# Two-layer block: forgetting attention, then an RWKV-7 style recurrent layer

A Trainium2 kernel in Tile, and a series of changes to it. Each change is traced through the code, then its result is given.

The kernel runs an attention layer and then a recurrent layer over 512 tokens of width 2048, held as 16 tiles of 128 channels. Large products split both operands into a high and a low float32r part, and `mm3` accumulates three matmuls per 128-row slice in a PSUM bank. In the second layer Python generators are resumed by `Flow` on a clock that `InOrder` advances with every matmul, and the order in which they issue becomes the order of the `pe`, `dve` and `act` queues through `issue_after`. Tile supplies semaphores and slots; the counters in `free` and the times in `rings` hold a generator back before it issues work that needs a buffer still in use. Intermediates such as `kTd`, `mxd` and `svd` pass between phases through DRAM tiles.

## The inputs

The reference program's inputs, by name, type and shape:

~~~text
x: float32 [1, 512, 2048]
c: float32 [1, 2048]
norm_w: float32 [2, 2048]
w_mod: float32 [2, 2048, 6144]
b_mod: float32 [2, 6144]
fox_w_in: float32 [1, 2048, 8224]
fox_b_f: float32 [1, 32]
fox_q_norm_w: float32 [1, 64]
fox_k_norm_w: float32 [1, 64]
fox_w_out: float32 [1, 2048, 2048]
rwkv_mu: float32 [1, 6, 2048]
rwkv_w_in: float32 [1, 4, 2048, 2048]
rwkv_w0: float32 [1, 2048]
rwkv_w1: float32 [1, 2048, 96]
rwkv_w2: float32 [1, 96, 2048]
rwkv_a0: float32 [1, 2048]
rwkv_a1: float32 [1, 2048, 96]
rwkv_a2: float32 [1, 96, 2048]
rwkv_v0: float32 [1, 2048]
rwkv_v1: float32 [1, 2048, 64]
rwkv_v2: float32 [1, 64, 2048]
rwkv_k_k: float32 [1, 2048]
rwkv_k_a: float32 [1, 2048]
rwkv_r_k: float32 [1, 32, 64]
rwkv_lnx_w: float32 [1, 2048]
rwkv_lnx_b: float32 [1, 2048]
rwkv_w_out: float32 [1, 2048, 2048]
~~~

## The kernel

This version passes the check below. Parts that the changes do not touch are left out, as marked.

~~~python
from contextlib import ExitStack, contextmanager
from heapq import heappop, heappush
import numpy as np
import concourse.bass as bass
import concourse.tile as tile
from concourse import mybir
from concourse.masks import make_identity
F = mybir.dt.float32
R = mybir.dt.float32r
AF = mybir.ActivationFunctionType
OP = mybir.AluOpType
AX = mybir.AxisListType
PSUM = bass.MemoryType.PSUM
DRAM = bass.MemoryType.DRAM
P = 128
T = 512
D = 2048
KT = D // P
WK = 4
H = 32
DH = 64
C = 64
NCH = T // C
NJ, UC = 4, 2
NG, NU = KT // NJ, NCH // UC
LW, LA_, LV = 96, 96, 64
NS0 = 32 + 5 * P
NS1 = 6 * P
NL = LW + LA_ + LV
EDEC = float(np.exp(-0.5))
LN2 = float(np.log(2.0))
V_NW, V_BM, V_MU = 0, 2, 8
V_W0, V_A0, V_V0, V_KK, V_KA, V_RK, V_LW, V_LB = 14, 15, 16, 17, 18, 19, 20, 21
V_C = 22
NV = 23
def wtiles(w):
    n = w.shape[1] // P
    return np.ascontiguousarray(w.reshape(KT, P, n, P).transpose(2, 1, 0, 3))
def lay(x, c, norm_w, w_mod, b_mod, fox_w_in, fox_b_f, fox_q_norm_w, fox_k_norm_w,
# ... lines 40 to 55 left out
    o["wst1"] = ac(rwkv_w_in[0, 1][:, :NS1].reshape(KT, P, NS1))
    o["lora"] = ac(np.concatenate([rwkv_w1[0], rwkv_a1[0], rwkv_v1[0]], 1).reshape(KT, P, NL))
    o["wr"], o["wk1"], o["wv1"], o["wz1"] = (wtiles(rwkv_w_in[0, i]) for i in range(4))
    o["wo1"] = wtiles(rwkv_w_out[0])
    o["w2"], o["a2"], o["v2"] = rwkv_w2[0], rwkv_a2[0], rwkv_v2[0]
    rows = [norm_w, b_mod.reshape(6, D), rwkv_mu[0], rwkv_w0, rwkv_a0, rwkv_v0, rwkv_k_k,
            rwkv_k_a, rwkv_r_k.reshape(1, D), rwkv_lnx_w, rwkv_lnx_b, c]
    o["vecs"] = ac(np.concatenate(rows, 0).reshape(NV, KT, P).transpose(2, 0, 1))
    o["qkw"] = ac(np.stack([np.tile(fox_q_norm_w[0], 2), np.tile(fox_k_norm_w[0], 2)], 1))
    o["bf"] = ac(fox_b_f.T)
    return {k: ac(v, dtype=np.float32) for k, v in o.items()}
class InOrder:
    def __init__(self, tc, engine):
        self.tc, self.engine, self.on, self.last, self.clock = tc, engine, False, None, None
    def __getattr__(self, name):
        f = getattr(self.engine, name)
        def issue(*a, **k):
            with ExitStack() as s:
                if self.on and self.last is not None:
                    s.enter_context(self.tc.issue_after(self.last.ins))
                self.last = f(*a, **k)
            if self.clock and name in ("matmul", "transpose"):
                o, n = a[0], 1
                for d in o.shape[1:]:
                    n *= d
                w = o.shape[0] if a[1].shape[0] > 64 else o.shape[0] * a[1].shape[0] / P
                self.clock.t += (1 if a[2].dtype == R else 4) * n * w / P / 2400
            return self.last
        return issue
    @contextmanager
    def behind(self):
        on, self.on = self.on, True
        yield
        self.on = on
class Flow:
    def __init__(self):
        self.t, self.n, self.heap = 0, 0, []
    def start(self, at, task):
        self.n += 1
        heappush(self.heap, (at, self.n, task))
    def run(self):
        while self.heap and self.heap[0][0] <= self.t:
            at, _, task = heappop(self.heap)
            d = next(task, None)
            if d is not None:
                self.start(max(at, self.t - 0.8) + d, task)
    def drain(self):
        while self.heap:
            self.t = max(self.t, self.heap[0][0])
            self.run()
def body(ctx, tc, a, out, dbg=None, stop=0):
# ... lines 107 to 110 left out
    cp = ctx.enter_context(tc.tile_pool(name="cp", bufs=1))
    wp = ctx.enter_context(tc.tile_pool(name="wp", bufs=4))
# ... lines 113 to 115 left out
    def act_pool(name, bufs):
        ast.close()
        cur["a"] = ast.enter_context(tc.tile_pool(name=name, bufs=bufs, side="right",
                                                   reuse_waits="tile"))
    pst = ExitStack()
    ctx.callback(pst.close)
    def psum(name, **tags):
        pst.close()
        cur["p"] = pst.enter_context(tc.tile_pool(name=name, bufs=1, space=PSUM,
                                                  reuse_waits="tile"))
        cur["t"] = tags
        assert sum(tags.values()) <= 8
    dr = ctx.enter_context(tc.tile_pool(name="dr", bufs=1, space=DRAM))
    def bank(tag, bufs=None):
        return cur["p"].tile([P, T], F, tag=tag, bufs=cur["t"][tag], name=tag)
    vecs = cp.tile([P, NV, KT], F, name="vecs")
    sp.dma_start(vecs, a["vecs"])
    qkw = cp.tile([P, 2], F, name="qkw")
    bf = cp.tile([32, 1], F, name="bf")
    ident = cp.tile([P, P], F, name="ident")
    make_identity(nc, ident)
    blk = cp.tile([P, P], F, name="blk")
# ... lines 138 to 140 left out
    onesD = cp.tile([P, P], F, name="onesD")
    pool.memset(onesD, 1.0 / D)
    eps = cp.tile([P, 1], F, name="eps")
    pool.memset(eps, 1e-6)
    one = cp.tile([P, 1], F, name="one")
# ... lines 146 to 148 left out
    qwn = cp.tile([P, 1], F, name="qwn")
    pool.tensor_scalar(qwn, qkw[:, 0:1], DH ** -0.5, None, op0=OP.mult)
    bsc = cp.tile([P, 2, KT], F, name="bsc")
    for l in range(2):
        pool.tensor_scalar(bsc[:, l, :], vecs[:, V_BM + 3 * l + 1, :], 1.0, None, op0=OP.add)
    mraw = cp.tile([P, 4, 2 * KT], F, name="mraw")
    shift = cp.tile([P, 2, KT], F, name="shift")
    scale = cp.tile([P, 2, KT], F, name="scale")
    gate = cp.tile([P, 2, KT], F, name="gate")
    lneps = cp.tile([P, 1], F, name="lneps")
    pool.memset(lneps, 64e-5)
    nfloor = cp.tile([P, 1], F, name="nfloor")
    pool.memset(nfloor, -2.0 ** 26 * 1e-24 / DH)
    floor = cp.tile([P, 1], F, name="floor")
    pool.memset(floor, 2.0 ** 26 * 1e-24 / DH)
    oka = cp.tile([P, KT], F, name="oka")
    pool.tensor_scalar(oka, vecs[:, V_KA, :], -1.0, 1.0, op0=OP.mult, op1=OP.add)
    omu = cp.tile([P, 3, KT], F, name="omu")
# ... lines 167 to 169 left out
    lnb = cp.tile([P, 1], F, name="lnb")
    pool.memset(lnb, 10.0 * LN2)
    center = cp.tile([P, P], F, name="center")
    pool.tensor_tensor(out=center, in0=ident, in1=blk, op=OP.subtract)
    blkr = cp.tile([P, P], R, name="blkr")
    centerr = cp.tile([P, P], R, name="centerr")
    vfT = dr.tile([KT, P, T], F, name="vfT")
    x1d = dr.tile([KT, P, T], F, name="x1d")
    qrow = dr.tile([4, H, T], F, name="qrow")
    krow = dr.tile([4, H, T], F, name="krow")
    h1d = dr.tile([KT, P, T + 1], F, name="h1d")
    atd = dr.tile([NG, P, NU, NJ, UC * C], F, name="atd")
    bkd = dr.tile([NG, P, NU, 2, NJ, UC * C], F, name="bkd")
    qtd = dr.tile([KT, P, NCH, C], F, name="qtd")
    mld = dr.tile([4, P, 32, 32], F, name="mld")
    qld = dr.tile([4, P, 32, 32], F, name="qld")
    kTd = dr.tile([KT, P, T], F, name="kTd")
    ipd = dr.tile([NG, P, NU, NJ, UC * C], F, name="ipd")
    aad = dr.tile([KT, P, T], F, name="aad")
    svd = dr.tile([KT, P, T], F, name="svd")
    rTd = dr.tile([NG, P, NU, NJ, UC * C], F, name="rTd")
    vvd = dr.tile([NG, P, NU, NJ, UC * C], F, name="vvd")
    vtd = dr.tile([NG, T, 2, NJ, DH], F, name="vtd")
    ypd = dr.tile([NG, P, NU, NJ, UC * C], F, name="ypd")
    gd = dr.tile([KT, P, T], F, name="gd")
    mxd = dr.tile([3, KT, P, T], F, name="mxd")
    ogd = dr.tile([KT, P, T], F, name="ogd")
    zrd = dr.tile([KT, P, T], F, name="zrd")
    def act_hi(hi, src):
        act.activation(hi, src, AF.Copy)
    def split(hi, lo, src):
        act_hi(hi, src)
        dve.tensor_tensor(out=lo, in0=src, in1=hi, op=OP.subtract)
    def new_act(k):
        hi = cur["a"].tile([P, T], R, tag="hi", name="hi")
        lo = cur["a"].tile([P, T], R, tag="lo", name="lo")
        return hi, lo
    def wload(src, nk, m, tag="", pool_=None, bufs=None):
        q = pool_ or wp
        raw = q.tile([P, nk, m], F, tag="raw" + tag, name="raw", bufs=bufs or (3 if q is wp else None))
        sp.dma_start(raw, src)
        hi = q.tile([P, nk, m], R, tag="whi" + tag, name="whi", bufs=bufs)
        lo = q.tile([P, nk, m], R, tag="wlo" + tag, name="wlo", bufs=bufs)
        split(hi, lo, raw)
        return hi, lo
    def mm3(o, w, k, x, first, last, m0=0, m1=P):
        wh, wl = w
        xh, xl = x
        pe.matmul(o, wh[:, k, m0:m1], xh, start=first, stop=False)
        pe.matmul(o, wl[:, k, m0:m1], xh, start=False, stop=False)
        pe.matmul(o, wh[:, k, m0:m1], xl, start=False, stop=last)
    def proj(src, A):
        o = bank("pj")
        for h in range(0, KT, WK):
            w = wload(src[:, h:h + WK, :], WK, P)
            for k in range(WK):
                mm3(o, w, k, A[h + k], h + k == 0, h + k == KT - 1)
        return o
    mdone = set()
    def mod_unit(mp, cb, l, part, t):
        for h in range(2):
            s = slice(h * D // 2, (h + 1) * D // 2)
            w = mp.tile([P, D // 2], F, tag="wm", name="wm", bufs=3)
# ... lines 233 to 246 left out
    def silu_c(mp):
        cb = mp.tile([P, D], F, name="cb", bufs=1)
        cs = mp.tile([P, KT], F, name="cs", bufs=1)
        i = act.activation(cs, vecs[:, V_C], AF.Silu)
        return cb, cs, i
    def table(name, after):
        with tc.issue_after(after.ins):
            i = act.preload_act_table_set(name)
        return tc.issue_after(i.ins)
    def rstd_of(q, src, e, ev, tag, refine=True, bufs=None):
        r = q.tile([P, T], F, tag=tag, name=tag, bufs=bufs)
        act.activation(r, src, AF.Ln, bias=e)
        act.activation(r, r, AF.Exp, scale=-0.5)
        if refine:
            u = q.tile([P, T], F, tag=tag + "u", name=tag + "u", bufs=1)
            dve.scalar_tensor_tensor(out=u, in0=src, scalar=ev, in1=r, op0=OP.add, op1=OP.mult)
            dve.scalar_tensor_tensor(out=u, in0=u, scalar=-0.5, in1=r, op0=OP.mult, op1=OP.mult)
            dve.scalar_tensor_tensor(out=r, in0=u, scalar=1.5, in1=r, op0=OP.add, op1=OP.mult)
        return r
    def load(q, src, tag, shape=(P, T), bufs=None):
        t = q.tile(list(shape), F, tag=tag, name=tag, bufs=bufs)
        sp.dma_start(t, src)
        return t
    freed, spent = set(), set()
    PLEAD = 4
    def backbone(fl, tiles, at, ready, ends, pairs=(), lead=6, pre=()):
# ... lines 273 to 287 left out
        def fetch(n):
            i, h = parts[n]
            raw = wp.tile([P, WK, P], F, tag="raw", name="raw", bufs=3)
# ... lines 291 to 294 left out
            hi = wp.tile([P, WK, P], R, tag="whi", name="whi")
            lo = wp.tile([P, WK, P], R, tag="wlo", name="wlo")
# ... lines 297 to 300 left out
        def ending(task, i):
            yield from task
            freed.add(i)
# ... lines 304 to 335 left out
    NZ = 9
    A = []
    act_pool("ap0", 16)
    psum("ps0", pj=2, ss=1, S=2, tr=2, pv=1)
    with ExitStack() as s0:
        lq = s0.enter_context(tc.tile_pool(name="lq", bufs=2, reuse_waits="tile"))
# ... lines 342 to 344 left out
        zq = zst.enter_context(tc.tile_pool(name="zs", bufs=1, side="right", reuse_waits="tile"))
        cbp = cst.enter_context(tc.tile_pool(name="cb", bufs=1, side="right", reuse_waits="tile"))
        zs = [zq.tile([P, T], F, name=f"zs{i}") for i in range(NZ)]
        with tc.tile_pool(name="st0", bufs=2, reuse_waits="tile") as q:
# ... lines 349 to 351 left out
            def xload(k):
                x = q.tile([P, T], F, tag=f"r{k}", name=f"x{k}", bufs=1)
                sp.dma_start(x, a["xT"][k])
                xs.append(x)
            def wm_load(n, parts=1):
                if n >= 2 * KT:
                    return
                w = q.tile([P, D], F, tag="wm", name="wm", bufs=3)
                m = D // parts
                for i in range(parts):
                    sp.dma_start(w[:, i * m:(i + 1) * m],
                                 a["wmodT"][0, (1 - n % 2) * KT + n // 2][:, i * m:(i + 1) * m])
                wms.append(w)
# ... lines 365 to 377 left out
            def w_load(k):
                if k < KT:
                    rws[k] = q.tile([P, 1, NS0], F, tag="raws", name="raw")
                    sp.dma_start(rws[k], a["wst0"][k:k + 1].rearrange("k p n -> p k n"))
            def w_hi(k):
                if k < KT:
                    hi = q.tile([P, 1, NS0], R, tag="whis", name="whi")
                    act_hi(hi, rws[k])
                    ws[k] = hi, q.tile([P, 1, NS0], R, tag="wlos", name="wlo")
            def operand(k):
                if k >= KT:
                    return
                xn = q.tile([P, T], F, tag="xn", name="xn")
# ... lines 391 to 403 left out
            def z_load(n):
                if n < len(zt):
                    j, g = zt[n]
                    zraw[n] = wp.tile([P, WK, P], F, tag="raw", name="raw", bufs=3)
                    sp.dma_start(zraw[n], a["wz"][j][:, g * WK:g * WK + WK, :])
            def z_split(n):
                if n < len(zt):
                    hi = wp.tile([P, WK, P], R, tag="whi", name="whi")
                    lo = wp.tile([P, WK, P], R, tag="wlo", name="wlo")
                    split(hi, lo, zraw.pop(n))
                    zw[n] = hi, lo
            def z_unit(n, i):
                j, g = zt[n]
                if i == 0:
                    zo[n] = bank("pj")
                mm3(zo[n], zw[n], i, A[g * WK + i], i == 0, i == WK - 1)
                if i == WK - 1:
                    zend.append(n)
            def zadds():
                while zend:
                    n = zend.pop(0)
                    j, g = zt[n]
                    if g == 0:
                        act.activation(zs[j], zo.pop(n), AF.Copy)
                    else:
                        dve.tensor_tensor(out=zs[j], in0=zs[j], in1=zo.pop(n), op=OP.add)
# ... lines 430 to 448 left out
            for k in range(KT):
                sq = q.tile([P, T], F, tag=("sq", "xn")[k % 2], name="sq")
# ... lines 451 to 462 left out
            rstd = q.tile([P, T], F, tag="rs0", name="rs0", bufs=1)
# ... lines 464 to 468 left out
            u = q.tile([P, T], F, tag="sq", name="rs0u")
# ... lines 470 to 530 left out
        q = sq0.enter_context(tc.tile_pool(name="at", bufs=2, reuse_waits="tile"))
        cmask = q.tile([P, T], F, name="cmask", bufs=1)
# ... lines 533 to 535 left out
        def until(i):
            while i is not None and i not in ends:
                yield 0.2
        def norm(j, i, o, e):
# ... lines 540 to 543 left out
            sq = q.tile([P, T], F, tag="sq", name="sq", bufs=1)
            act.activation(sq, o, AF.Square)
            yield 0.6
            h = q.tile([P, T], R, tag="sqh", name="h", bufs=1)
            l = q.tile([P, T], R, tag="sql", name="l", bufs=1)
# ... lines 549 to 556 left out
            r = q.tile([P, T], F, tag="rs", name="rs", bufs=1)
# ... lines 558 to 560 left out
            u = q.tile([P, T], F, tag="sq", name="rsu", bufs=1)
# ... lines 562 to 565 left out
            t = q.tile([P, T], F, tag="t", name="t")
# ... lines 567 to 572 left out
        HS = (slice(0, 64), slice(64, 128))
        OFF = [0, 1, 3, 6]
        def gates(fp):
            u, e, lf = (q.tile([P, T], F, tag="Sm", name=n, bufs=3)[0:32] for n in "uel")
# ... lines 577 to 584 left out
            on, cum = (q.tile([P, T], F, tag=f"pT{i}0", name="on", bufs=1)[0:32]
# ... lines 586 to 590 left out
            for i, (sg, row, r0) in enumerate(((1.0, qrow, 2), (-1.0, krow, 0))):
                hr = q.tile([P, T], R, tag=f"k1{i}", name="cr", bufs=1)[0:32]
                pr = q.tile([P, 10 * P], F, tag="pr", name="cs")
# ... lines 594 to 604 left out
        def score(qk, pr, i):
# ... lines 606 to 608 left out
            S = bank("S")
# ... lines 610 to 612 left out
            Sm = q.tile([P, T], F, tag="Sm", name="Sm", bufs=3)
            mx = q.tile([P, 3], F, tag="mx", name="mx", bufs=6)
# ... lines 615 to 622 left out
            rc = q.tile([P, 1], F, tag="rc", name="rc", bufs=4)
            dve.reciprocal(rc, mx[:, 2:3])
            pool.tensor_scalar(pi, pi, rc, 1.0, op0=OP.mult, op1=OP.mult)
        def pair(j):
# ... lines 627 to 629 left out
            qs, ks = (q.tile([68, 2, T], R, tag=n + "2", name=n + "2", bufs=1) for n in "qk")
# ... lines 631 to 633 left out
            for h in range(2):
                s, t = HS[h], HS[1 - h]
                q1, k1 = (q.tile([P, T], R, tag=f"{n}1{h}", name=n + "1", bufs=1)
# ... lines 637 to 652 left out
            for h in range(2):
                prs.append(q.tile([P, 10 * P], F, tag="pr", name="pr"))
# ... lines 655 to 662 left out
            for h in range(2):
                ts = []
                for b in range(4):
# ... lines 666 to 671 left out
                    t = q.tile([P, m], F, tag=f"pT{h}{b}", name="pT", bufs=1)
# ... lines 673 to 687 left out
            t = lq.tile([P, T], F, tag="og", name="og")
# ... lines 689 to 692 left out
        def values(j, o, e):
            yield from until(e)
            vT = q.tile([P, T], F, tag="vT", name="vT", bufs=1)
# ... lines 696 to 702 left out
            v = q.tile([P, 4, P], F, tag="vt", name="vt", bufs=3)
# ... lines 704 to 706 left out
        def first():
            t = lq.tile([P, T], F, tag="z", name="k0")
# ... lines 709 to 718 left out
        def zfin(j, o, e):
            yield from until(e)
            z = q.tile([P, T], F, tag="zt", name="zt", bufs=2)
            act.activation(z, o, AF.Copy)
            yield 0.6
            pool.tensor_tensor(out=zs[j], in0=zs[j], in1=z, op=OP.add)
            yield 1.5
            sp.dma_start(zrd[j], zs[j])
        def mods(us):
            for u in us:
                fl.start(fl.t, mod_unit(q, cb, *u))
                yield MOD
        def zed(j, o, e):
            z = lq.tile([P, T], F, tag="z", name="z")
# ... lines 733 to 764 left out
        def gatings():
# ... lines 766 to 771 left out
            xp.append(s0.enter_context(tc.tile_pool(name="x1", bufs=1)))
            gz.append(gst.enter_context(tc.tile_pool(name="gz", bufs=1, reuse_waits="tile")))
# ... lines 774 to 778 left out
        def halve(k, g):
            G.append(new_act(k))
            act_hi(G[k][0], g)
            yield 0.6
            dve.tensor_tensor(out=G[k][1], in0=g, in1=G[k][0], op=OP.subtract)
            ready.add((id(G), k))
        def gathering():
            for k in range(KT - 2):
                while k not in gdone or (id(A), k) not in spent:
                    yield 0.1
                fl.start(fl.t, halve(k, gs[k]))
                yield 0.3
        def output(j, o, e):
            xr = load(lq, a["xT"][j], "z")
            yield from until(e)
            x = xp[0].tile([P, T], F, name=f"x1{j}")
# ... lines 795 to 798 left out
            if j == 0:
                act.preload_act_table_set("natural_log_exp_and_others")
                acc.append(xp[0].tile([P, T], F, name="acc"))
                act.activation(acc[0], x, AF.Square)
            else:
                sq = lq.tile([P, T], F, tag="og", name="sq")
# ... lines 805 to 848 left out
        A = []
        ks = [bank(t) for t in ("pj", "pj", "x", "x", "S", "S")]
        with tc.tile_pool(name="st1", bufs=2, reuse_waits="tile") as q:
            rws, ws, xns, hps, gms, mks = ({} for _ in range(6))
            def w_load(k):
                if k < KT:
                    rws[k] = q.tile([P, 1, NS1], F, tag="raws", name="raw", bufs=3)
                    sp.dma_start(rws[k], a["wst1"][k:k + 1].rearrange("k p n -> p k n"))
            def w_hi(k):
                if k < KT:
                    hi = q.tile([P, 1, NS1], R, tag="whis", name="whi", bufs=3)
                    act_hi(hi, rws[k])
                    ws[k] = hi, q.tile([P, 1, NS1], R, tag="wlos", name="wlo", bufs=3)
            def hidden(k):
                if k >= KT:
                    return
                xn = q.tile([P, T], F, tag="xn", name="xn")
                dve.scalar_tensor_tensor(out=xn, in0=x1[k], scalar=scale[:, 1, k:k + 1],
                                         in1=rstd1, op0=OP.mult, op1=OP.mult)
                xns[k] = xn
            def shifted(k):
                if k >= KT:
                    return
                xn = xns.pop(k)
                hp = hps[k] = q.tile([P, T + 1], F, tag="hp", name="hp", bufs=5)
                pool.memset(hp[:, 0:1], 0.0)
                act.activation(hp[:, 1:], xn, AF.Identity, bias=shift[:, 1, k:k + 1])
                sp.dma_start(h1d[k], hp)
                g = gms[k] = q.tile([P, T], F, tag="g", name="g", bufs=4)
                act.activation(g, hp[:, 1:], AF.Copy, scale=omu[:, 0, k:k + 1])
            def mix(k):
                if k >= KT:
                    return
                m = mks[k] = q.tile([P, T], F, tag="m", name="m")
                dve.scalar_tensor_tensor(out=m, in0=hps[k][:, 0:T],
                                         scalar=vecs[:, V_MU + 2, k:k + 1], in1=gms.pop(k),
                                         op0=OP.mult, op1=OP.add)
                A.append(new_act(k))
                act_hi(A[k][0], m)
            def mixr(k):
                if k >= KT:
                    return
                m = q.tile([P, T], F, tag="mr", name="mr")
                hp = hps.pop(k)
                act.activation(m, hp[:, 1:], AF.Copy, scale=omu[:, 1, k:k + 1])
                dve.scalar_tensor_tensor(out=m, in0=hp[:, 0:T], scalar=vecs[:, V_MU, k:k + 1],
                                         in1=m, op0=OP.mult, op1=OP.add)
                sp.dma_start(mxd[1, k], m)
            def w_lo(k):
                if k < KT:
                    dve.tensor_tensor(out=ws[k][1], in0=rws.pop(k), in1=ws[k][0],
                                      op=OP.subtract)
            def low(k):
                if k < KT:
                    dve.tensor_tensor(out=A[k][1], in0=mks.pop(k), in1=A[k][0],
                                      op=OP.subtract)
# ... lines 905 to 919 left out
            for k in range(KT):
# ... lines 921 to 929 left out
                for i, o in enumerate(ks):
                    mm3(o, w, 0, A[k], k == 0, k == KT - 1, i * P, (i + 1) * P)
    def col(v, j):
        return vecs[:, v, j:j + 1]
    def c3(t):
        return t.rearrange("p (c t) -> p c t", c=NCH)
    def u3(t):
        return t.rearrange("p (u t) -> p u t", u=NU)
    def of(d, j):
        return d[j // NJ][:, :, j % NJ]
    fl = Flow()
    NK = KT - len(ks)
    mq = ctx.enter_context(tc.tile_pool(name="mq", bufs=2, reuse_waits="tile"))
    vst = ExitStack()
    ctx.callback(vst.close)
    vq = vst.enter_context(tc.tile_pool(name="vq", bufs=2, reuse_waits="tile"))
    pools = ExitStack()
    ctx.callback(pools.close)
    q = pools.enter_context(tc.tile_pool(name="kq", bufs=2, reuse_waits="tile"))
# ... lines 949 to 953 left out
    def until(i):
        while i not in ends:
            yield 0.2
    NHP = 5
    free = {"m": NHP, "eI": 1, "eN": 1, "bk": 1, "B": 1, "gab": 12, "qt": 5, "chunk": 4, "prk": 2, "bv": 2, "z": 2, "sv": 1, "vf": 2}
    rings = {"S": {}, "x": {}}
    def need(tag):
        r = rings[tag]
        while len(r) > 1 and r[len(r) - 2] > fl.t:
            yield 0.2
        r[len(r)] = 1e9
        return len(r) - 1
    def need2(tag):
        r = rings[tag]
        while any(r[i] > fl.t for i in range(max(0, len(r) - 2), len(r))):
            yield 0.1
        n = len(r)
        r[n] = r[n + 1] = 1e9
        return n, n + 1
    def read(tag, n):
        rings[tag][n] = fl.t + 0.7
    def means(q, w, x, th, tl):
        hi = q.tile([P, T], R, tag=th, name="mhi")
        lo = q.tile([P, T], R, tag=tl, name="mlo")
        act_hi(hi, x)
        yield 0.6
        dve.tensor_tensor(out=lo, in0=x, in1=hi, op=OP.subtract)
        yield 1.8
        n = yield from need("S")
        ss = bank("S")
        pe.matmul(ss, w, hi, start=True, stop=False)
        pe.matmul(ss, w, lo, start=False, stop=True)
        return ss, n
    def take(tag):
        while not free[tag]:
            yield 0.2
        free[tag] -= 1
    def mixed(i, to, old, k, m):
        while len(to) < k or k and (id(old), k - 1) not in spent:
            yield 0.1
        to.append(new_act(k))
        act_hi(to[k][0], m)
        yield 0.5
        e = pool if (k + 1) % (2, 2, 99)[i] == 0 else dve
        e.tensor_tensor(out=to[k][1], in0=m, in1=to[k][0], op=OP.subtract)
        ready.add((id(to), k))
        free["m"] += 1
    def mixing(i, to, old):
        for k in range(KT):
            while (i, k) not in premixed:
                yield 0.2
            yield from take("m")
            fl.start(fl.t + 2, mixed(i, to, old, k, load(mq, mxd[i, k], "hp", bufs=NHP)))
            yield 0.1
    premixed = {(1, k) for k in range(KT)}
    def keep(j, o):
        t = mq.tile([P, T], F, tag="z", name="kt")
        act.activation(t, o, AF.Copy)
        yield 1.5
        sp.dma_start(kTd[j], t)
    lspan = ((0, LW), (LW, LW + LA_), (NL - P, NL))
    lb, la = [], []
    LTILES = (((0, 0, 0, 64), (1, 64, LW, 64)),
              ((2, 0, LW + LA_, LV), (0, 64, 64, 32), (1, 96, LW + 64, 32)))
    def lora_k(q, k):
        if k == 0:
            lb.extend(bank("S") for _ in range(2))
        hp = load(mq, h1d[k], "hp", (P, T + 1), bufs=NHP)
        w = load(q, a["lora"][k], "rawl", (P, NL))
        yield 4
        ns = (1, 4, 3)
        d = q.tile([P, T], F, tag="d", name="d")
        pool.tensor_tensor(out=d, in0=hp[:, 0:T], in1=hp[:, 1:], op=OP.subtract)
        yield 1.4
        ms = []
        for n in ns:
            ms.append(q.tile([P, T], F, tag=f"m{n}", name="m"))
            dve.scalar_tensor_tensor(out=ms[-1], in0=d, scalar=vecs[:, V_MU + n, k:k + 1],
                                     in1=hp[:, 1:], op0=OP.mult, op1=OP.add)
            yield 0.7
        yield 1.5
        sp.dma_start(mxd[0, k], ms[2])
        premixed.add((0, k))
        for o, group in zip(lb, LTILES):
            for i, p, m, n in group:
                pe.matmul(o[p:p + n], w[:, m:m + n], ms[i], start=k == 0, stop=k == KT - 1,
                          skip_group_check=True)
            yield 1
        if k == KT - 1:
            lb.extend([None] * 2)
    def lora_act(q):
        for n, (m0, m1), fn, nm in zip(range(2), lspan, (AF.Tanh, AF.Copy), "wa"):
            t = q.tile([m1 - m0, T], F, tag="t", name="t", bufs=1)
            for o, group in zip(lb, LTILES):
                for i, p, m, w in group:
                    if i == n:
                        act.activation(t[m - m0:m - m0 + w], o[p:p + w], fn)
            h = q.tile([m1 - m0, T], R, tag=nm + "h", name=nm + "h", bufs=1)
            l = q.tile([m1 - m0, T], R, tag=nm + "l", name=nm + "l", bufs=1)
            split(h, l, t)
            la.append((h, l))
        t = q.tile([2 * LV, T], F, tag="t", name="t", bufs=1)
        o = lb[1][0:LV]
        for i in range(2):
            act.activation(t[i * LV:i * LV + LV], o, AF.Copy)
        h = q.tile([2 * LV, T], R, tag="vh", name="vh", bufs=1)
        l = q.tile([2 * LV, T], R, tag="vl", name="vl", bufs=1)
        pool.memset(l[LV:].bitcast(F), 0.0)
        act_hi(h, t)
        dve.tensor_tensor(out=l[0:LV], in0=t[0:LV], in1=h[0:LV], op=OP.subtract)
        la.append((h, l))
    uw = {}
    def lora_w(q, g, n):
        nm, rows = (("w2", LW), ("a2", LA_), ("v2", LV))[n]
        raw = load(q, a[nm][:, g * T:(g + 1) * T], "w2r", (rows, T), bufs=3)
        if n == 2:
            wh = q.tile([2 * LV, T], R, tag="v2h", name="v2h", bufs=2)
        else:
            wh = q.tile([rows, T], R, tag="w2h", name="w2h", bufs=4)
            wl = q.tile([rows, T], R, tag="w2l", name="w2l", bufs=4)
        yield 6.5
        act_hi(wh[0:rows], raw)
        yield 1.2
        if n == 2:
            dve.tensor_tensor(out=wh[LV:], in0=raw, in1=wh[0:LV], op=OP.subtract)
        else:
            dve.tensor_tensor(out=wl, in0=raw, in1=wh, op=OP.subtract)
        yield 1.2
        uw[g, n] = (wh,) if n == 2 else (wh, wl)
    def lora_up(q, j, n):
        while (j // 4, n) not in uw:
            yield 0.2
        v = (V_W0, V_A0, V_V0)[n]
        w = [w[:, j % 4 * P:j % 4 * P + P] for w in uw[j // 4, n]]
        x = la[n]
        o = bank("xS"[(3 * j + n) % 2])
        pe.matmul(o, w[0], x[0], start=True, stop=False)
        if n < 2:
            pe.matmul(o, w[1], x[0], start=False, stop=False)
        pe.matmul(o, w[0][0:x[1].shape[0]], x[1], start=False, stop=True)
        t = q.tile([P, T], F, tag="sig", name="sig", bufs=6)
        yield 0.7
        i = act.activation(t, o, AF.Sigmoid, bias=col(v, j))
        if n == 0:
            yield 0.8
            ip = q.tile([P, T], F, tag="ip", name="ip", bufs=3)
# ... lines 1100 to 1108 left out
        if (j, n) == (KT - 1, 2):
            tables.enter_context(table("natural_log_exp_and_others", i))
    def values(j, o, e):
        while (j, 2) not in ups:
            yield 0.2
        yield from take("vf")
        yield from take("sv")
        sv = load(vq, svd[j], "sv", bufs=1)
        vv = load(vq, vfT[j], "vf", bufs=2)
        yield 5
        yield from until(e)
        dve.tensor_tensor(out=vv, in0=vv, in1=o, op=OP.subtract)
        yield 0.7
        dve.tensor_tensor(out=vv, in0=vv, in1=sv, op=OP.mult)
        free["sv"] += 1
        yield 0.7
        dve.tensor_tensor(out=vv, in0=vv, in1=o, op=OP.add)
        freed.add(e)
        yield 3
        sp.dma_start(of(vvd, j), u3(vv))
        n = yield from need("S")
        tr = bank("S")
        for i in range(4):
            pe.transpose(tr[:, i * P:(i + 1) * P], vv[:, i * P:(i + 1) * P], ident)
        yield 1
        vt = vq.tile([P, 4, P], F, tag="vt", name="vt", bufs=1)
        act.activation(vt, tr.rearrange("p (i c) -> p i c", i=4), AF.Copy)
        read("S", n)
        yield 2.5
        for h in range(2):
            sp.dma_start(vtd[j // NJ].rearrange("(i p) h j d -> h j p i d", i=4)[h, j % NJ],
                         vt[:, :, DH * h:DH * h + DH])
        free["vf"] += 1
        vd.add(j)
    def mixz(q, k):
        yield from take("m")
        hp = load(mq, h1d[k], "hp", (P, T + 1), bufs=NHP)
        yield 5
        m = q.tile([P, T], F, tag="mm", name="m", bufs=2)
        act.activation(m, hp[:, 1:], AF.Copy, scale=omu[:, 2, k:k + 1])
        yield 1.5
        dve.scalar_tensor_tensor(out=m, in0=hp[:, 0:T], scalar=vecs[:, V_MU + 5, k:k + 1],
                                 in1=m, op0=OP.mult, op1=OP.add)
        free["m"] += 1
        yield 1.5
        sp.dma_start(mxd[2, k], m)
        premixed.add((2, k))
    md = set()
    gabs, eIs, qts = {}, [], []
    def keys(q, j):
        ip = q.tile([P, T], F, tag="ip", name="ip", bufs=2)
        sp.dma_start(u3(ip), of(ipd, j))
        kt = load(q, kTd[j], "kt", bufs=2)
        aa = load(q, aad[j], "aa", bufs=2)
        yield 8
        sq = q.tile([P, T], F, tag="sq", name="sq")
        act.activation(sq, kt, AF.Square, scale=col(V_KK, j))
        yield from take("eI")
        eI = eIs[0]
        act.activation(eI[:, :, 1:], c3(ip), AF.Exp, scale=-EDEC)
        yield 2.2
        ss, n = yield from means(q, blkr, sq, "mh", "ml")
        yield 0.7
        t = q.tile([P, T], F, tag="t", name="t")
        act.activation(t, ss, AF.Relu, scale=2.0 ** 26, bias=nfloor)
        read("S", n)
        act.activation(t, t, AF.Ln, bias=floor)
        act.activation(t, t, AF.Exp, scale=-0.5, bias=lnb)
        yield from take("eN")
        eN = q.tile([P, NCH, C], F, tag="eN", name="eN")
        act.activation(eN, c3(ip), AF.Exp, scale=EDEC)
        yield 2
        kk = q.tile([P, NCH, C], F, tag="kk", name="kk")
        dve.scalar_tensor_tensor(out=kk, in0=c3(kt), scalar=col(V_KK, j), in1=c3(t),
                                 op0=OP.mult, op1=OP.mult)
        at = q.tile([P, NCH, C], F, tag="at", name="at", bufs=2)
        yield 0.7
        dve.scalar_tensor_tensor(out=at, in0=kk, scalar=-1.0, in1=eI[:, :, 0:C],
                                 op0=OP.mult, op1=OP.mult)
        free["eI"] += 1
        yield 0.7
        yield from take("bk")
        bk = q.tile([P, 2, NCH, C], F, tag="bk", name="bk")
        dve.tensor_tensor(out=kk, in0=kk, in1=c3(aa), op=OP.mult)
        yield 0.7
        dve.tensor_tensor(out=bk[:, 0], in0=kk, in1=eN, op=OP.mult)
        yield 0.7
        act.activation(aa, aa, AF.Identity, scale=col(V_KA, j), bias=oka[:, j:j + 1])
        yield 0.8
        dve.tensor_tensor(out=kk, in0=c3(aa), in1=c3(kt), op=OP.mult)
        yield 0.7
        dve.tensor_tensor(out=bk[:, 1], in0=kk, in1=eN, op=OP.mult)
        free["eN"] += 1
        yield 1
        sp.dma_start(of(atd, j), u3(at.rearrange("p c t -> p (c t)")))
        for i in range(2):
            sp.dma_start(bkd[j // NJ][:, :, i, j % NJ], u3(bk[:, i].rearrange("p c t -> p (c t)")))
        yield 1.5
        yield from take("gab")
        gab = q.tile([P, 2, 4, C], F, tag="gab", name="gab", bufs=12)
        ns = yield from need2("S")
        gs = [bank("S") for _ in ns]
        for c in range(4):
            for h in range(2):
                pe.matmul(gs[h][:, c * P:(c + 1) * P],
                          bk[HS[h], 0, 2 * c:2 * c + 2].rearrange("p c t -> p (c t)"),
                          at[HS[h], 2 * c:2 * c + 2].rearrange("p c t -> p (c t)"),
                          start=True, stop=True)
        yield 0.7
        for h in range(2):
            g3 = gs[h].rearrange("p (c t) -> p c t", c=4)
            act.activation(gab[0:64, h], g3[0:64, :, 0:C], AF.Copy)
            act.activation(gab[64:128, h], g3[64:128, :, C:P], AF.Copy)
            read("S", ns[h])
            yield 0.7
        gabs[j] = gab
        free["bk"] += 1
        yield 1.5
# ... lines 1227 to 1239 left out
    def invert(q, grp):
# ... lines 1241 to 1243 left out
        m = q.tile([P, 32, 32], F, tag="lane", name="lane", bufs=2)
        sp.dma_start(m, mld[grp])
        for s in range(1, 31):
            n = 31 - s
            t = q.tile([P, s, n], F, tag="lt", name="lt")
# ... lines 1249 to 1260 left out
    def inverse(q, js):
        RS = (slice(0, 32), slice(32, 64)), (slice(64, 96), slice(96, 128))
# ... lines 1263 to 1274 left out
        for qt in qs:
            t11 = q.tile([P, NCH, 32], F, tag="t11", name="t11", bufs=2)
# ... lines 1277 to 1290 left out
        for i in range(2):
            us = q.tile([P, NCH, 32], F, tag="us", name="us", bufs=2)
# ... lines 1293 to 1320 left out
    HS = (slice(0, 64), slice(64, 128))
    OS = (slice(64, 128), slice(0, 64))
    QP, GP, svs, staged = [], [], {}, {}
    def stage(q, g, u):
        rt = q.tile([P, NJ, UC, C], F, tag="rt", name="rt", bufs=2)
        sp.dma_start(rt.rearrange("p j c t -> p j (c t)"), rTd[g][:, u])
        bk = q.tile([P, NJ, UC, 2, C], F, tag="bk", name="bk", bufs=2)
# ... lines 1328 to 1334 left out
        prk = q.tile([P, NJ, UC, C], F, tag="prk", name="prk", bufs=2)
        sp.dma_start(prk.rearrange("p j c t -> p j (c t)"), ipd[g][:, u])
        yield STW
        eI = q.tile([P, NJ, UC, C], F, tag="eI", name="eI", bufs=2)
        act.activation(eI, prk, AF.Exp, scale=-EDEC)
        yield 1
        dec = q.tile([P, NJ, UC], F, tag="dec", name="dec", bufs=3)
# ... lines 1342 to 1353 left out
        for c in range(UC):
            yield from take("chunk")
            m = NCH * g + UC * u + c
            L, SV = ([q.tile([P, NJ] + w, F, tag=f"{m}{h}", name=f"{m}{h}", bufs=4)
# ... lines 1358 to 1373 left out
    def products(q, m, c, L, SV, qp, bk, eI, dec):
# ... lines 1375 to 1407 left out
        tok = q.tile([P, NJ, 2, C], F, tag="tok", name="tok", bufs=4)
# ... lines 1409 to 1411 left out
    def bonus(q, g, u, prk):
        vv = q.tile([P, T], F, tag="vv", name="vv", bufs=1)
# ... lines 1414 to 1420 left out
        bv = q.tile([P, T], F, tag="bv", name="bv", bufs=2)
# ... lines 1422 to 1426 left out
    def hop():
        n = fl.t // HOP
        while fl.t // HOP == n:
            yield 0.1
    def recur(q):
        for m in range(NG * NCH):
# ... lines 1433 to 1449 left out
            xs = q.tile([P, NJ, C], F, tag="xs", name="xs", bufs=2)
# ... lines 1451 to 1485 left out
    def normed(q, g, u, y):
        ys = q.tile([P, T], F, tag="ys", name="ys")
# ... lines 1488 to 1494 left out
        dc = q.tile([P, T], F, tag="ys", name="dc")
        sq = q.tile([P, T], F, tag="sq", name="sq", bufs=2)
# ... lines 1497 to 1523 left out
    def recept(j, o, e):
        yield from until(e)
        t = mq.tile([P, T], F, tag="z", name="r")
        act.activation(t, o, AF.Copy)
        yield 1.5
        sp.dma_start(of(rTd, j), u3(t))
        rd.add(j)
    def gated(j, o, e):
        yield from until(e)
        yield from take("z")
        z = mq.tile([P, T], F, tag="z", name="z")
# ... lines 1535 to 1539 left out
        yp = mq.tile([P, T], F, tag="yp", name="yp", bufs=1)
# ... lines 1541 to 1553 left out
    def halve(k, g):
        G.append(new_act(k))
        act_hi(G[k][0], g)
        yield 0.6
        dve.tensor_tensor(out=G[k][1], in0=g, in1=G[k][0], op=OP.subtract)
        ready.add((id(G), k))
    def gated_act(k, g):
        while len(G) < k or k and (id(Az), k - 1) not in spent:
            yield 0.1
        yield from halve(k, g)
        free["m"] += 1
    def gathering():
        for k in range(KT - 2):
            while k not in zd:
                yield 0.2
            yield from take("m")
            fl.start(fl.t + 2.5, gated_act(k, load(mq, gd[k], "hp", bufs=NHP)))
            yield 0.1
    def output(j, o, e):
        yield from take("m")
        x = load(mq, x1d[j], "hp", bufs=NHP)
        yield from until(e)
        dve.scalar_tensor_tensor(out=x, in0=o, scalar=gate[:, 1, j:j + 1], in1=x,
                                 op0=OP.mult, op1=OP.add)
        sp.dma_start(out[j], x)
        free["m"] += 1
    def kept(j, o, e):
        yield from until(e)
        yield from keep(j, o)
    STW = 5
    DG, DINV = (3,), 32
    HOP = 3.9
    INV, KEY = 54, 9.8
    def side(q):
        for j, o in enumerate(ks):
            fl.start(0, keep(j, o))
        for k in range(KT):
            fl.start(fl.t, lora_k(q, k))
            yield 5.2
        while len(lb) < 4:
            yield 0.2
        yield 0.5
        pools.close()
        q = pools.enter_context(tc.tile_pool(name="uq", bufs=2, reuse_waits="tile"))
        for n in range(3):
            fl.start(fl.t, lora_w(q, 0, n))
        rmask = q.tile([P, NCH, C], F, name="rmask", bufs=1)
# ... lines 1601 to 1605 left out
        for j in range(KT):
            for n in range(3):
# ... lines 1608 to 1610 left out
                yield 0.8
        while len(ups) < 3 * KT:
            yield 0.2
        yield 3
        pools.close()
        kp = pools.enter_context(tc.tile_pool(name="kp", bufs=1, reuse_waits="tile"))
        eIs.append(kp.tile([P, NCH, C + 1], F, name="eI"))
        for i in range(5):
            qts.append(kp.tile([P, NCH, C], F, name=f"qt{i}"))
            for r in (32, 96):
                pool.memset(qts[i][r:r + 32, :, 0:32], 0.0)
        pool.memset(eIs[0][:, :, 0:1], 1.0)
        for j in range(KT):
            if "v" in dbg:
                print("keys", j, fl.t, len(ends))
            fl.start(fl.t, keys(kp, j))
            fl.start(fl.t + 5, mixz(kp, j))
            yield KEY
        while len(qd) < KT or len(premixed) < 3 * KT:
            yield 0.2
        yield 3
        pools.close()
        rk = pools.enter_context(tc.tile_pool(name="rk", bufs=1, reuse_waits="tile"))
        for i in range(4):
            QP.append([rk.tile([P, NJ, C], F, name=f"QP{i}{h}") for h in range(2)])
            GP.append([rk.tile([P, NJ, C], F, name=f"GP{i}{h}") for h in range(2)])
# ... lines 1637 to 1639 left out
        def stages():
            for n in range(NG * NU):
                g, u = divmod(n, NU)
                while any(NJ * g + i not in rd for i in range(NJ)):
                    yield 0.2
                yield from stage(rk, g, u)
        fl.start(fl.t, stages())
        fl.start(fl.t, recur(rk))
    fl.start(0, side(q))
    Av, Ar, Az, G = [], [], [], []
    ready = {(id(A), k) for k in range(KT)}
# ... lines 1651 to 1656 left out
    for e in (pe, dve, act):
        e.on = True
    pe.clock = fl
    freed.clear()
# ... lines 1661 to 1666 left out
def build(nc, arrays, dbg=(), stop=0):
    a = {k: nc.dram_tensor("in_" + k, v.shape, mybir.dt.from_np(v.dtype),
                           kind="ExternalInput").ap() for k, v in arrays.items()}
    out = nc.dram_tensor("out_0_dram", (KT, P, T), F, kind="ExternalOutput").ap()
    d = {k: nc.dram_tensor("dbg_" + k, s, F, kind="ExternalOutput").ap() for k, s in dbg}
    with tile.TileContext(nc) as tc, ExitStack() as ctx:
        body(ctx, tc, a, out, d, stop)
    return out
def kernel(**inputs):
    import concourse.bacc as bacc
    from concourse.bass_utils import run_bass_kernel_spmd
    arrays = lay(**{k: np.asarray(v) for k, v in inputs.items()})
    nc = bacc.Bacc("TRN2", target_bir_lowering=False, num_devices=1)
    build(nc, arrays)
    r = run_bass_kernel_spmd(nc, [{"in_" + k: v for k, v in arrays.items()}], core_ids=[0])
    o = r.results[0]["out_0_dram"]
    return np.ascontiguousarray(o.reshape(D, T).T)[None]
~~~

## The check

Each version is built for the chip and then run in the instruction-level simulator with its race detector on. The run must end, and the outputs must be finite and agree with the reference within bounds. A version can fail by a data race (a PSUM bank conflict among them), a semaphore race, a deadlock, NaN or inf, wrong values, a read of memory that it has not written, or a refusal by the build. The simulator fills memory that was never written with NaN and refuses most reads of bytes that still belong to an earlier tile. Tile gives a tile its slot at its first write; tiles of one tag take their slots in the order in which the code first writes them, while other ready work may be reordered; a deadlock over slots is found when the kernel is built.

## Change 1, to the kernel above

~~~diff
--- before.py
+++ after.py
@@ -1013,41 +1013,47 @@
         sp.dma_start(kTd[j], t)
     lspan = ((0, LW), (LW, LW + LA_), (NL - P, NL))
     lb, la = [], []
-    LTILES = (((0, 0, 0, 64), (1, 64, LW, 64)),
-              ((2, 0, LW + LA_, LV), (0, 64, 64, 32), (1, 96, LW + 64, 32)))
     def lora_k(q, k):
         if k == 0:
-            lb.extend(bank("S") for _ in range(2))
+            lb.extend(bank(t) for t in "SSy")
         hp = load(mq, h1d[k], "hp", (P, T + 1), bufs=NHP)
-        w = load(q, a["lora"][k], "rawl", (P, NL))
+        raw = load(q, a["lora"][k], "rawl", (P, NL))
         yield 4
+        wh = q.tile([P, 1, NL], R, tag="whl", name="whl")
+        wl = q.tile([P, 1, NL], R, tag="wll", name="wll")
+        act_hi(wh[:, 0], raw)
         ns = (1, 4, 3)
+        ms = [q.tile([P, T], F, tag=f"m{n}", name="m", bufs=1 + (n == 3)) for n in ns]
         d = q.tile([P, T], F, tag="d", name="d")
         pool.tensor_tensor(out=d, in0=hp[:, 0:T], in1=hp[:, 1:], op=OP.subtract)
+        ts = [tuple(q.tile([P, T], R, tag=f"m{x}{n}", name="m" + x) for x in "hl") for n in ns]
         yield 1.4
-        ms = []
-        for n in ns:
-            ms.append(q.tile([P, T], F, tag=f"m{n}", name="m"))
-            dve.scalar_tensor_tensor(out=ms[-1], in0=d, scalar=vecs[:, V_MU + n, k:k + 1],
-                                     in1=hp[:, 1:], op0=OP.mult, op1=OP.add)
+        for i in range(5):
+            if i == 1:
+                dve.tensor_tensor(out=wl[:, 0], in0=raw, in1=wh[:, 0], op=OP.subtract)
+            if i < 3:
+                dve.scalar_tensor_tensor(out=ms[i], in0=d,
+                                         scalar=vecs[:, V_MU + ns[i], k:k + 1],
+                                         in1=hp[:, 1:], op0=OP.mult, op1=OP.add)
+            if 1 <= i < 4:
+                act_hi(ts[i - 1][0], ms[i - 1])
+            if 2 <= i:
+                e = pool if i - 2 < 1 else dve
+                e.tensor_tensor(out=ts[i - 2][1], in0=ms[i - 2], in1=ts[i - 2][0],
+                                op=OP.subtract)
             yield 0.7
-        yield 1.5
+        yield 1
         sp.dma_start(mxd[0, k], ms[2])
         premixed.add((0, k))
-        for o, group in zip(lb, LTILES):
-            for i, p, m, n in group:
-                pe.matmul(o[p:p + n], w[:, m:m + n], ms[i], start=k == 0, stop=k == KT - 1,
-                          skip_group_check=True)
+        for t, o, (m0, m1) in ((ts[i], lb[i], lspan[i]) for i in (1, 2, 0)):
+            mm3(o[0:m1 - m0, :], (wh, wl), 0, t, k == 0, k == KT - 1, m0, m1)
             yield 1
         if k == KT - 1:
-            lb.extend([None] * 2)
+            lb.append(None)
     def lora_act(q):
-        for n, (m0, m1), fn, nm in zip(range(2), lspan, (AF.Tanh, AF.Copy), "wa"):
+        for o, (m0, m1), fn, nm in zip(lb, lspan, (AF.Tanh, AF.Copy), "wa"):
             t = q.tile([m1 - m0, T], F, tag="t", name="t", bufs=1)
-            for o, group in zip(lb, LTILES):
-                for i, p, m, w in group:
-                    if i == n:
-                        act.activation(t[m - m0:m - m0 + w], o[p:p + w], fn)
+            act.activation(t, o[0:m1 - m0], fn)
             h = q.tile([m1 - m0, T], R, tag=nm + "h", name=nm + "h", bufs=1)
             l = q.tile([m1 - m0, T], R, tag=nm + "l", name=nm + "l", bufs=1)
             split(h, l, t)
~~~

`lora_k` now splits weights and mixed inputs into high and low parts and accumulates three products with `mm3` in three banks, and `lora_act` reads each of its first two results from one bank. Two things are to be checked: whether `lb[1][0:LV]`, read for the third result, holds the `v1` product, and whether `lb` still reaches the length for which `side` waits.

The columns of `a["lora"]` are `rwkv_w1`, `rwkv_a1` and `rwkv_v1` side by side: 0 to 95, 96 to 191 and 192 to 255. `lspan` is (0, 96), (96, 192), (128, 256), and the new loop sends `ts[i]` and `lspan[i]` to `lb[i]`. Rows 0 to 95 of `lb[1]` therefore hold the `a1` product, and the `v1` product stands in rows 64 to 127 of `lb[2]`.

The line `o = lb[1][0:LV]` belonged to the deleted `LTILES`, whose entry `(2, 0, LW + LA_, LV)` put `v1` at row 0 of the second bank. It now names the first 64 rows of `a1`. Both copies into `t`, and from them `h` and `l`, carry these rows into `la[2]`, which `lora_up` multiplies by the `v2` weights before the `AF.Sigmoid` with `V_V0`.

The list gets three banks from `"SSy"` and one `None` at `k == KT - 1`, so `while len(lb) < 4` ends after the last `mm3`. `side` goes on; every tile's value gate is finite and formed from the wrong projection.

Verdict: it gives wrong values.

Result: the version gave wrong values.

~~~text
output 0 (1, 512, 2048): relative error 6.545e-01 (under 2e-2 is asked for); farthest at (0, 8, 1099): 22.702451705932617 for -405.6849670410156
~~~

## Change 2, to the kernel above

~~~diff
--- before.py
+++ after.py
@@ -1013,47 +1013,53 @@
         sp.dma_start(kTd[j], t)
     lspan = ((0, LW), (LW, LW + LA_), (NL - P, NL))
     lb, la = [], []
-    LTILES = (((0, 0, 0, 64), (1, 64, LW, 64)),
-              ((2, 0, LW + LA_, LV), (0, 64, 64, 32), (1, 96, LW + 64, 32)))
     def lora_k(q, k):
         if k == 0:
-            lb.extend(bank("S") for _ in range(2))
+            lb.extend(bank(t) for t in "SSy")
         hp = load(mq, h1d[k], "hp", (P, T + 1), bufs=NHP)
-        w = load(q, a["lora"][k], "rawl", (P, NL))
+        raw = load(q, a["lora"][k], "rawl", (P, NL))
         yield 4
+        wh = q.tile([P, 1, NL], R, tag="whl", name="whl")
+        wl = q.tile([P, 1, NL], R, tag="wll", name="wll")
+        act_hi(wh[:, 0], raw)
         ns = (1, 4, 3)
+        ms = [q.tile([P, T], F, tag=f"m{n}", name="m", bufs=1 + (n == 3)) for n in ns]
         d = q.tile([P, T], F, tag="d", name="d")
         pool.tensor_tensor(out=d, in0=hp[:, 0:T], in1=hp[:, 1:], op=OP.subtract)
+        ts = [tuple(q.tile([P, T], R, tag=f"m{x}{n}", name="m" + x) for x in "hl") for n in ns]
         yield 1.4
-        ms = []
-        for n in ns:
-            ms.append(q.tile([P, T], F, tag=f"m{n}", name="m"))
-            dve.scalar_tensor_tensor(out=ms[-1], in0=d, scalar=vecs[:, V_MU + n, k:k + 1],
-                                     in1=hp[:, 1:], op0=OP.mult, op1=OP.add)
+        for i in range(5):
+            if i == 1:
+                dve.tensor_tensor(out=wl[:, 0], in0=raw, in1=wh[:, 0], op=OP.subtract)
+            if i < 3:
+                dve.scalar_tensor_tensor(out=ms[i], in0=d,
+                                         scalar=vecs[:, V_MU + ns[i], k:k + 1],
+                                         in1=hp[:, 1:], op0=OP.mult, op1=OP.add)
+            if 1 <= i < 4:
+                act_hi(ts[i - 1][0], ms[i - 1])
+            if 2 <= i:
+                e = pool if i - 2 < 1 else dve
+                e.tensor_tensor(out=ts[i - 2][1], in0=ms[i - 2], in1=ts[i - 2][0],
+                                op=OP.subtract)
             yield 0.7
-        yield 1.5
+        yield 1
         sp.dma_start(mxd[0, k], ms[2])
         premixed.add((0, k))
-        for o, group in zip(lb, LTILES):
-            for i, p, m, n in group:
-                pe.matmul(o[p:p + n], w[:, m:m + n], ms[i], start=k == 0, stop=k == KT - 1,
-                          skip_group_check=True)
+        for t, o, (m0, m1) in ((ts[i], lb[i], lspan[i]) for i in (1, 2, 0)):
+            mm3(o[0:m1 - m0, :], (wh, wl), 0, t, k == 0, k == KT - 1, m0, m1)
             yield 1
         if k == KT - 1:
-            lb.extend([None] * 2)
+            lb.append(None)
     def lora_act(q):
-        for n, (m0, m1), fn, nm in zip(range(2), lspan, (AF.Tanh, AF.Copy), "wa"):
+        for o, (m0, m1), fn, nm in zip(lb, lspan, (AF.Tanh, AF.Copy), "wa"):
             t = q.tile([m1 - m0, T], F, tag="t", name="t", bufs=1)
-            for o, group in zip(lb, LTILES):
-                for i, p, m, w in group:
-                    if i == n:
-                        act.activation(t[m - m0:m - m0 + w], o[p:p + w], fn)
+            act.activation(t, o[0:m1 - m0], fn)
             h = q.tile([m1 - m0, T], R, tag=nm + "h", name=nm + "h", bufs=1)
             l = q.tile([m1 - m0, T], R, tag=nm + "l", name=nm + "l", bufs=1)
             split(h, l, t)
             la.append((h, l))
         t = q.tile([2 * LV, T], F, tag="t", name="t", bufs=1)
-        o = lb[1][0:LV]
+        o = lb[2][P - LV:]
         for i in range(2):
             act.activation(t[i * LV:i * LV + LV], o, AF.Copy)
         h = q.tile([2 * LV, T], R, tag="vh", name="vh", bufs=1)
~~~

`lora_k` now splits weights and inputs into high and low parts and accumulates with `mm3` into three banks, from which `lora_act` takes its results, the third from `lb[2][P - LV:]`. Two things are to be checked: whether those rows hold the `v1` product under `lspan`, and whether all readers of each single-buffered `ms` tile are issued before the next `lora_k` writes that tag.

`a["lora"]` holds `rwkv_v1` in columns 192 to 255, and `lspan[2]` is (`NL - P`, `NL`), that is 128 to 256. `mm3` puts column 128 + r in row r of `lb[2]`, so `v1` fills rows 64 to 127. `P - LV` is 64, and `lb[2][P - LV:]` is exactly these rows, accumulated from `ts[2]`, the mix with `V_MU + 3`. The first two results start at row 0 of their own banks, as `o[0:m1 - m0]` reads them.

The buffer count is `1 + (n == 3)`, so `ms[0]` and `ms[1]` have one slot each. Counted from a call's start, `ms[0]` is written at 5.4 and read by `act_hi` at 6.1 and by `pool` at 6.8; `ms[1]` is written at 6.1 and read at 6.8 and 7.5. `side` starts the calls 5.2 apart, so the next writes are issued at 10.6 and 11.3, after all four readers. The `dve` write can wait only on earlier work. `ms[2]`, stored at 9.9, has two slots.

Verdict: it passes the check.

Result: the version passed the check.

## Change 3, on top of change 2

~~~diff
--- before.py
+++ after.py
@@ -29,6 +29,7 @@
 NL = LW + LA_ + LV
 EDEC = float(np.exp(-0.5))
 LN2 = float(np.log(2.0))
+HP = 32
 V_NW, V_BM, V_MU = 0, 2, 8
 V_W0, V_A0, V_V0, V_KK, V_KA, V_RK, V_LW, V_LB = 14, 15, 16, 17, 18, 19, 20, 21
 V_C = 22
@@ -1009,13 +1010,33 @@
     def keep(j, o):
         t = mq.tile([P, T], F, tag="z", name="kt")
         act.activation(t, o, AF.Copy)
+        sq = vq.tile([P, T], F, tag="sv", name="sq", bufs=1)
+        act.activation(sq, o, AF.Square, scale=col(V_KK, j))
+        hi = vq.tile([P, T], R, tag="vf", name="sqh", bufs=2)
+        act_hi(hi, sq)
         yield 1.5
         sp.dma_start(kTd[j], t)
+        fl.start(fl.t, summed(j, sq, hi))
+    def summed(j, sq, hi):
+        lo = vq.tile([P, T], R, tag="vf", name="sql", bufs=2)
+        dve.tensor_tensor(out=lo, in0=sq, in1=hi, op=OP.subtract)
+        yield 2.5
+        while not nb:
+            yield 0.2
+        w = pick[:, HP - 2 - 2 * j:2 * HP - 2 - 2 * j]
+        pe.matmul(nb[0][0:HP], w, hi, start=len(nd) == 0, stop=False)
+        pe.matmul(nb[0][0:HP], w, lo, start=False, stop=len(nd) == KT - 1)
+        nd.add(j)
+    nb, nd, rk_ = [], set(), []
+    pick = vq.tile([P, 2 * HP - 2], R, name="pick", bufs=1)
+    pool.memset(pick.bitcast(F), 0.0)
+    act.activation(pick[:, HP - 2:HP], blk[:, 0:P:DH], AF.Copy)
     lspan = ((0, LW), (LW, LW + LA_), (NL - P, NL))
     lb, la = [], []
     def lora_k(q, k):
         if k == 0:
             lb.extend(bank(t) for t in "SSy")
+            nb.append(bank("y"))
         hp = load(mq, h1d[k], "hp", (P, T + 1), bufs=NHP)
         raw = load(q, a["lora"][k], "rawl", (P, NL))
         yield 4
@@ -1150,7 +1171,7 @@
         yield from take("m")
         hp = load(mq, h1d[k], "hp", (P, T + 1), bufs=NHP)
         yield 5
-        m = q.tile([P, T], F, tag="mm", name="m", bufs=2)
+        m = q.tile([P, T], F, tag="mm", name="m")
         act.activation(m, hp[:, 1:], AF.Copy, scale=omu[:, 2, k:k + 1])
         yield 1.5
         dve.scalar_tensor_tensor(out=m, in0=hp[:, 0:T], scalar=vecs[:, V_MU + 5, k:k + 1],
@@ -1160,33 +1181,29 @@
         sp.dma_start(mxd[2, k], m)
         premixed.add((2, k))
     md = set()
-    gabs, eIs, qts = {}, [], []
+    gabs, eIs, qts, spread = {}, [], [], []
     def keys(q, j):
         ip = q.tile([P, T], F, tag="ip", name="ip", bufs=2)
         sp.dma_start(u3(ip), of(ipd, j))
         kt = load(q, kTd[j], "kt", bufs=2)
         aa = load(q, aad[j], "aa", bufs=2)
         yield 8
-        sq = q.tile([P, T], F, tag="sq", name="sq")
-        act.activation(sq, kt, AF.Square, scale=col(V_KK, j))
         yield from take("eI")
         eI = eIs[0]
         act.activation(eI[:, :, 1:], c3(ip), AF.Exp, scale=-EDEC)
-        yield 2.2
-        ss, n = yield from means(q, blkr, sq, "mh", "ml")
-        yield 0.7
-        t = q.tile([P, T], F, tag="t", name="t")
-        act.activation(t, ss, AF.Relu, scale=2.0 ** 26, bias=nfloor)
-        read("S", n)
-        act.activation(t, t, AF.Ln, bias=floor)
-        act.activation(t, t, AF.Exp, scale=-0.5, bias=lnb)
         yield from take("eN")
         eN = q.tile([P, NCH, C], F, tag="eN", name="eN")
         act.activation(eN, c3(ip), AF.Exp, scale=EDEC)
-        yield 2
+        yield 0.8
+        n = yield from need("S")
+        t = bank("S")
+        pe.matmul(t, spread[0][:, j], rk_[0], start=True, stop=False)
+        pe.matmul(t, spread[0][:, j], rk_[1], start=False, stop=True)
+        yield 0.9
         kk = q.tile([P, NCH, C], F, tag="kk", name="kk")
         dve.scalar_tensor_tensor(out=kk, in0=c3(kt), scalar=col(V_KK, j), in1=c3(t),
                                  op0=OP.mult, op1=OP.mult)
+        read("S", n)
         at = q.tile([P, NCH, C], F, tag="at", name="at", bufs=2)
         yield 0.7
         dve.scalar_tensor_tensor(out=at, in0=kk, scalar=-1.0, in1=eI[:, :, 0:C],
@@ -1621,6 +1638,17 @@
         pools.close()
         kp = pools.enter_context(tc.tile_pool(name="kp", bufs=1, reuse_waits="tile"))
         eIs.append(kp.tile([P, NCH, C + 1], F, name="eI"))
+        while len(nd) < KT:
+            yield 0.2
+        r = kp.tile([HP, T], F, tag="kk", name="rk")
+        act.activation(r, nb[0][0:HP], AF.Relu, scale=2.0 ** 26, bias=nfloor[0:HP])
+        act.activation(r, r, AF.Ln, bias=floor[0:HP])
+        act.activation(r, r, AF.Exp, scale=-0.5, bias=lnb[0:HP])
+        rk_.extend(kp.tile([HP, T], R, name="rk" + x) for x in "hl")
+        split(*rk_, r)
+        spread.append(kp.tile([HP, KT, P], R, name="spread"))
+        act.activation(spread[0].rearrange("p j (h c) -> p (j h) c", h=2),
+                       ident[0:HP, 0:HP].unsqueeze(2).broadcast_to([HP, HP, DH]), AF.Copy)
         for i in range(5):
             qts.append(kp.tile([P, NCH, C], F, name=f"qt{i}"))
             for r in (32, 96):
~~~

The key norms move from `keys` into `keep` and `summed`, which collect them in one bank, and `keys` spreads the result back through a matmul with `spread`. Two things are to be checked: whether the `sv` and `vf` slots can be granted in the order in which `keep` and `summed` write them, and whether `nb[0]` holds one complete accumulation over all `j` when `r` reads it.

`side` starts six `keep` calls at time 0, and each runs to `yield 1.5` before any `summed` begins. The act queue, kept in issue order, thus receives copy, `sq`, `hi` for j = 0, then copy, `sq`, `hi` for j = 1, and so on. Tag `sv` has one slot. `sq` of j = 0 takes it and keeps it until its last reader, the subtraction that writes `lo` in `summed(0)`.

That `lo` has tag `vf`, which `hi` also uses, with two slots. In code order the tag's writes are `hi` of j = 0 to 5 and only then `lo` of j = 0. So `lo` of 0 comes after `hi` of 1; `hi` of 1 reads `sq` of 1; `sq` of 1 waits for the `sv` slot; that slot waits for `lo` of 0. The circle is closed, and the act queue stops at the second `sq`.

`nb[0]` would be complete: one `start` at an empty `nd`, 32 matmuls, and `r` behind `while len(nd) < KT`. The build never orders that far.

Verdict: it deadlocks.

Result: the version deadlocked.

~~~text
DeadlockException: Deadlock detected!
Tile hp_11786 (needed by I-11787, InstDMACopy from kernel.py::77) is waiting for a slot of tag 'hp' (without tag= or offset=, a tile's tag is its name) of pool 'mq' (bufs=5); all of that tag's slots are held by hp_11433, hp_11514, hp_11575, hp_11648, hp_11719.
Tile sq_11401 (needed by I-11402, InstActivation from kernel.py::77) is waiting for a slot of tag 'sv' of pool 'vq' (bufs=1); all of that tag's slots are held by sq_11395.
Tile raw_11543 (needed by I-11544, InstDMACopy from kernel.py::77) is waiting for a slot of tag 'raw' (without tag= or offset=, a tile's tag is its name) of pool 'wp' (bufs=3); all of that tag's slots are held by raw_11391, raw_11467, raw_11512.
[cut]
~~~
